# A change to a kernel

A Trainium2 kernel in raw Bass. Each change is traced through the code before it is run; then its result is given, and at the end why.

## The inputs

From the reference program:

~~~python
D_MODEL = 1024
BATCH = 1
SEQ = 512
DEPTH = 1
CTX_LEN = 256
GRID_W = 64
D_MIX = D_MODEL
HEAD_DIM = 64
ATT_HEADS = 8
ATT_KV_HEADS = 2
GQA_GROUP = ATT_HEADS // ATT_KV_HEADS
D_ATT = ATT_HEADS * HEAD_DIM
D_ATT_KV = ATT_KV_HEADS * HEAD_DIM
ATT_SCALE = HEAD_DIM ** -0.5
ROPE_THETA = 10000.0
ROPE_PAIRS = HEAD_DIM // 4
Q_BLOCK = 128
RWKV_HEADS = 8
RWKV_HEAD = 64
D_RWKV = RWKV_HEADS * RWKV_HEAD
D_DECAY_LORA = 64
D_AAA_LORA = 64
D_GATE_LORA = 128
D_RWKV_IN = 3 * D_RWKV + D_DECAY_LORA + D_AAA_LORA + D_GATE_LORA
D_IN = D_ATT + 2 * D_ATT_KV + D_RWKV_IN
ATT_CUTS = (D_ATT, D_ATT + D_ATT_KV, D_ATT + 2 * D_ATT_KV)
RWKV_CUTS = (D_RWKV, 2 * D_RWKV, 3 * D_RWKV, 3 * D_RWKV + D_DECAY_LORA,
             3 * D_RWKV + D_DECAY_LORA + D_AAA_LORA)
N_EXPERTS = 16
CAPACITY_FACTOR = 2
D_EXPERT = D_MODEL
N_MOD = 6
LN_EPS = 1e-5
RMS_EPS = 1e-6
GN_EPS = 64e-5
L2_EPS = 1e-12
ALPHA = (2.0 * DEPTH) ** 0.25
BETA = (8.0 * DEPTH) ** -0.25
DEPTH_2 = 2
N_HEADS_DIL = 6
def setup_inputs(seed=0):
    out = dict(first_inputs(seed))
    for name, value in second_inputs(seed + 1).items():
        if name != "x":
            out[name + "_2"] = value
    return out
def setup_inputs(seed=0):
    import zlib
    import numpy as np
    out = dict(_drawn_inputs(seed))
    spreads = {}
    factors = {'q_gain': 8.0,
     'k_gain': 8.0,
     'decay_up': 8.0,
     'lnx_g': 4.031,
     'lnx_b': 8.0,
     'diff_subln_gain_2': 4.851}
    for name, (base, spread) in spreads.items():
        noise = np.random.default_rng([zlib.crc32(name.encode()), seed]).standard_normal(out[name].shape)
        drawn = base * np.exp(spread * noise) if base else spread * noise
        out[name] = __import__('jax').numpy.asarray(drawn.astype(out[name].dtype))
    for name, factor in factors.items():
        out[name] = (out[name] * factor).astype(out[name].dtype)
    return out
~~~

## The kernel

This version passes the check below. Parts that the changes do not touch are left out, as marked.

~~~python
from contextlib import ExitStack
import math
import numpy as np
import concourse.bass as bass
from concourse import mybir
F32 = mybir.dt.float32
F32R = mybir.dt.float32r
ALU = mybir.AluOpType
ACT = mybir.ActivationFunctionType
AX = mybir.AxisListType
P = 128
D = 1024
KD = D // P
T, TC = 512, 256
NT, NTC = T // P, TC // P
NTA = NT + NTC
NALL = T + TC
# ... lines 18 to 22 left out
NF = FF // P
# ... lines 24 to 26 left out
SLOT = 4096
RING = 4
NEG = -1.0e30
def constants():
    t = np.arange(P)
    ident = np.eye(P, dtype=np.float32)
    cum = np.zeros((2, P, 258), np.float32)
# ... lines 34 to 36 left out
    first = (s <= mid) * 1.0
# ... lines 38 to 40 left out
    cum[0, :, 257] = 1.0 - first[:, 0]
    last = (s >= P - 1 - mid) * 1.0
    cum[1, :, 0:128] = (s >= q) * 1.0 - last
    cum[1, :, 128:256] = (s > q) * 1.0 - last
    cum[1, :, 256] = last[:, 0]
    cum[1, :, 257] = 1.0 - last[:, 0]
# ... lines 47 to 58 stand in the diff
    inv = (np.float32(10000.0) ** (-np.arange(16, dtype=np.float32) / np.float32(16))).astype(np.float32)
    ang = np.stack([pos // 64, pos % 64], -1).astype(np.float32)[:, :, None] * inv
    rope = np.stack([np.cos(ang), np.sin(ang)], 1).reshape(NT, P, 64).transpose(1, 0, 2).astype(np.float32)
    slots = np.tile(np.arange(1, CAP + 1, dtype=np.float32), (P, 1))
    x = np.arange(896)[None, :] - 384
    rel = t[:, None] - x
    mult = np.zeros(rel.shape)
# ... lines 66 to 80 left out
    def past(self, *key):
        lane, n = self.known.get(key, ("pe", 0))
        assert not self.final or key in self.known, key
        return self.sems[lane], n
class Lane:
    def __init__(self, name, engine, sem, marks):
        self.name, self.engine, self.sem, self.marks = name, engine, sem, marks
        self.wait_ge = engine.wait_ge
        self.n = 0
    def did(self, ins, *key):
        self.n += 1
        if key:
            self.marks.now[key] = (self.name, self.n)
    def name_last(self, *key):
        self.marks.now[key] = (self.name, self.n)
    def own(self):
        return self.sem, self.n
def build(nc, a, out, known, final, upto, debug):
    ctx = ExitStack()
    marks = Marks(known, final)
    with ctx:
# ... lines 102 to 117 left out
        banks = ctx.enter_context(nc.psum_tensor("banks", [P, 8, 512], F32))
        used = [0]
        def shaped(ap, shape):
            if len(shape) > 1:
                names = " ".join("abcde"[:len(shape)])
                ap = ap.rearrange(f"p ({names}) -> p {names}", **{k: v for k, v in zip("abcde", shape)})
            return ap
        def region(off, *shape):
            n = int(np.prod(shape))
            if off < RING_WORDS:
                assert off + n <= RING_WORDS, (off, shape)
                return shaped(ring[:, off:off + n], shape)
            assert off + n <= ARENA, (off, shape)
            return shaped(arena[:, off - RING_WORDS:off - RING_WORDS + n], shape)
# ... lines 132 to 135 left out
            def take(self, *shape):
                r = region(self.at, *shape)
                self.at += int(np.prod(shape))
                assert self.at <= self.end, ("arena", self.at, self.end)
                return r
# ... lines 141 to 152 left out
        past = marks.past
        V, S, TE, G = nc.vector, nc.scalar, nc.tensor, nc.gpsimd
        views = {"final_x": None}
        def program(l_):
# ... lines 157 to 198 left out
            def stage(name, fence=True, **fns):
                if me.name == "sp":
                    stages.append(name)
                    return
                fn = fns.get(me.name)
                if fn is not None:
                    if stages and fence:
                        for other in ("pe", "act", "dve", "pool"):
                            me.wait_ge(*past("end", stages[-1], other))
                    fn(me)
                me.name_last("end", name, me.name)
                stages.append(name)
# ... lines 211 to 226 left out
            def products(name, groups, act_extra=None, dve_extra=None, pool_fn=None, units=(), depth=2, fence=True, before=None, presplit=0):
# ... lines 228 to 280 left out
            def copy_out(dst, view=lambda b: b):
                def read(l, bank):
                    if l is act:
                        l.did(S.activation(dst, view(bank), ACT.Copy).then_inc(l.sem, 1))
                    else:
                        l.did(V.tensor_copy(dst, view(bank)).then_inc(l.sem, 1))
# ... lines 287 to 292 left out
            ident = keep.take(P)
# ... lines 294 to 548 left out
                    def read(l, bank, j=j, t0=t0, t1=t1, o=o):
                        if j >= 2 and t0 == 0:
                            l.wait_ge(*past("shifted", j - 2))
                        l.did(S.activation(pb[:, j % 2, t0 + o:t1 + o], bank[:, 0:t1 - t0], ACT.Copy).then_inc(l.sem, 1),
                              "projected", j, t0)
# ... lines 554 to 570 left out
            def attention(name, heads, width, score, val, dst, scale, bufs, bias=None, lam=None, need=(), diags=None):
# ... lines 572 to 593 left out
                def f_pe(l):
                    for k in need:
                        l.wait_ge(*smalls[k])
                    def turn(u):
                        i, h, t = units[u]
                        l.wait_ge(*past(name, "P", u))
                        for g in range((n_key[t] + 3) // 4):
# ... lines 601 to 603 left out
                            for j in range(4 * g, min(4 * g + 4, n_key[t])):
                                turned = banks[:, b, (j - 4 * g) * P:(j - 4 * g + 1) * P]
# ... lines 606 to 611 left out
                            l.did(ins.then_inc(l.sem, 1), name, "turned", u, g)
# ... lines 613 to 635 left out
                            l.did(ins.then_inc(l.sem, 1), name, "S", u)
# ... lines 637 to 640 left out
                def f_dve(l):
                    def finish(u):
# ... lines 643 to 648 left out
                        p1 = sb(u)[:, 0:w]
# ... lines 650 to 662 left out
                                                         op0=ALU.mult, op1=ALU.add).then_inc(l.sem, 1), name, "P", u)
                        else:
                            l.did(V.tensor_scalar(p1, p1, c[:, 4:5], None, ALU.mult).then_inc(l.sem, 1), name, "P", u)
# ... lines 666 to 697 left out
                                               ACT.Copy).then_inc(l.sem, 1), name, "T", u, g)
# ... lines 699 to 721 left out
            def part_two():
                hole = Stack(base.at, base.at + KD * NALL)
# ... lines 724 to 743 left out
                def qk_dve(l):
# ... lines 745 to 777 left out
                    for t in range(NT):
# ... lines 779 to 789 left out
                        l.did(V.tensor_tensor(t2, r3, r4, ALU.add).then_inc(l.sem, 1))
# ... lines 791 to 805 left out
                def qk_pool(l):
                    l.did(G.memset(pad2, 0.0).then_inc(l.sem, 1), "pad2_clear")
                    l.did(G.tensor_copy(wide2, sel[:, 0:1].to_broadcast([P, P])).then_inc(l.sem, 1), "wide2")
                stage("qk_norm", pe=qk_pe, dve=qk_dve, act=qk_act, pool=qk_pool)
                gs = []
                for k in range(4):
                    def read(l, bank, k=k):
                        for h in range(2):
                            hs = slice(64 * h, 64 * h + 64)
                            copy_out(qz[hs, 2 * k + h, :], lambda b, hs=hs: b[hs, :])(l, bank)
# ... lines 816 to 818 left out
                def zero_q(l):
                    for h in range(NH):
                        z = 64 - 64 * (h % 2)
                        l.did(G.memset(qz[z:z + 64, h, :], 0.0).then_inc(l.sem, 1))
# ... lines 823 to 837 left out
            def part_three():
                low = Stack(0, RING * SLOT)
                hole = Stack(base.at, base.at + KD * NALL)
                sft_at = base.at + KD * NALL + 64
                high = after_proj.branch()
                high.at -= NT * 768 + NTC * 256
# ... lines 844 to 856 stand in the diff
                both = lambda v: v.rearrange("p q (x c) -> p q x c", x=3)[:, :, 0::2, :]
                ytm = high.take(NT, 512)
# ... lines 859 to 880 stand in the diff
                kd, bb = pre.take(2, 4, P), pre.take(2, 4, P)
                E1, Em, E0 = pre.take(2, 4, P), pre.take(2, 4, P), pre.take(2, 4, P)
                order = [[4, 5, 0, 1, 2, 3], [5, 4, 3, 2, 1, 0]]
                small("rwkv", [(masks, a["k_gram"].rearrange("d p n -> p d n")),
                               (levm, a["k_lev"].rearrange("d p l n -> p d l n")),
                               (cum, a["k_cum"].rearrange("d p n -> p d n")),
# ... lines 887 to 904 left out
                def gates_pool(l):
                    l.did(G.memset(upd[64:128], 0.0).then_inc(l.sem, 1))
                    l.did(G.memset(upi[0:64], 0.0).then_inc(l.sem, 1))
                stage("rwkv_gates", act=gates, dve=gates_dve, pool=gates_pool)
                gs = []
                for j in range(4):
                    for t0, t1 in ((0, T), (T, NALL)):
                        def read(l, bank, j=j, t0=t0, t1=t1):
                            l.did(V.tensor_scalar(sq[:, j, t0:t1], bank[:, 0:t1 - t0], L2_EPS ** 2, None, ALU.max).then_inc(l.sem, 1),
                                  "kk_squares")
# ... lines 915 to 928 left out
                    l.did(S.activation(sq, sq, ACT.Exp, scale=-0.5).then_inc(l.sem, 1), "kk_over")
                def unit_kk(l):
                    l.wait_ge(*past("kk_over"))
                    l.did(V.tensor_tensor(kkn, kkn, sq, ALU.mult).then_inc(l.sem, 1))
# ... lines 933 to 941 stand in the diff
                    nm = f"rwkv{n}"
                    tok = [slice(order[d][n] * P, order[d][n] * P + P) for d in range(2)]
                    gs = []
                    for d in range(2):
                        def read(l, bank, d=d):
                            l.did(V.tensor_tensor(sw[:, d, :], bank, w0[:, d, :], ALU.add).then_inc(l.sem, 1), nm, "w", d)
                        def read_a(l, bank, d=d):
                            l.did(V.tensor_tensor(aa[:, d], four(bank), col4(26 + 4 * d), ALU.add).then_inc(l.sem, 1), nm, "a_in", d)
                        gs.append({"by": "dve", "read": read, "mms": acc(lambda b: b, [(sft[:, 12, tok[d]], upd[:, d, :])])})
                        gs.append({"by": "dve", "read": read_a, "mms": [
                            ("m", (lambda b, j=j: b[:, j * P:(j + 1) * P]), upi[:, d, j * P:(j + 1) * P], sft[:, 12, tok[d]],
                             True, True) for j in range(4)]})
                    def act_x(l):
                        for d in range(2):
                            l.wait_ge(*past(nm, "w", d))
# ... lines 957 to 966 stand in the diff
                            l.did(V.scalar_tensor_tensor(out=kd[:, d], in0=aa[:, d], scalar=-1.0, in1=col4(18), op0=ALU.add,
                                                         op1=ALU.mult).then_inc(l.sem, 1))
                            l.did(V.tensor_tensor(bb[:, d], kkn[:, :, tok[d]], aa[:, d], ALU.mult).then_inc(l.sem, 1))
# ... lines 970 to 976 stand in the diff
                            l.did(S.activation(E1[:, d], four(bank), ACT.Exp, scale=-DECAY_K).then_inc(l.sem, 1))
                            l.did(S.activation(Em[:, d], four(bank), ACT.Exp, scale=DECAY_K).then_inc(l.sem, 1))
                        def read0(l, bank, d=d):
                            l.did(S.activation(E0[:, d], four(bank), ACT.Exp, scale=-DECAY_K).then_inc(l.sem, 1), nm, "exps", d)
# ... lines 981 to 988 left out
                    def dve_y(l):
                        l.wait_ge(*l.own())
                        for d in range(2):
                            l.wait_ge(*past(nm, "exps", d))
                            qs = slice(4 * d, 4 * d + 4)
# ... lines 994 to 1108 stand in the diff
                    def seq_pe(l):
                        for d in range(2):
                            v = vtm[:, order[d][n]]
                            if n:
                                l.wait_ge(*past(sq_, "state", d))
                            for q in range(4 * d, 4 * d + 4):
                                if n:
                                    TE.matmul(banks[:, d, js(q)], RA[:, q, 0:P], state[:, d, q % 4, :], start=True, stop=False)
                                for h in range(2):
# ... lines 1118 to 1130 stand in the diff
                            l.wait_ge(*past(sq_, "U", d))
                            c = order[d][n]
                            if n < NTA - 1:
                                for q in range(4 * d, 4 * d + 4):
                                    TE.matmul(banks[:, 4 + d, js(q)], BKt[:, q, 0, :], both(U_[:, d])[:, q % 4], start=True, stop=False)
                                    ins = TE.matmul(banks[:, 4 + d, js(q)], BKt[:, q, 1, :], both(vtm[:, c])[:, q % 4],
# ... lines 1137 to 1147 left out
                    def seq_act(l):
                        for d in range(2):
                            l.wait_ge(*past(sq_, "Wmade", d))
                            l.did(S.activation(both(W_[:, d]), of_bank(banks[:, d, :]), ACT.Copy).then_inc(l.sem, 1), sq_, "W", d)
                        for d in range(2):
                            l.wait_ge(*past(sq_, "Umade", d))
                            l.did(S.activation(both(U_[:, d]), of_bank(banks[:, 2 + d, :]), ACT.Copy).then_inc(l.sem, 1), sq_, "U", d)
                    def seq_dve(l):
# ... lines 1156 to 1165 left out
                        for d in range(2):
                            c = order[d][n]
                            if n < NTA - 1:
                                l.wait_ge(*past(sq_, "Smade", d))
                                own = sum_[:, d]
                                if n:
# ... lines 1172 to 1175 left out
                                    l.did(V.tensor_tensor(state[:, d], state[:, d], own, ALU.add).then_inc(l.sem, 1))
                                else:
                                    l.did(V.tensor_tensor(state[:, d], four(banks[:, 4 + d, :]), ones2.unsqueeze(1)
                                                          .to_broadcast([P, 4, P]), ALU.mult).then_inc(l.sem, 1))
                            if c < NT:
                                l.wait_ge(*past(sq_, "Ymade", d))
                                first = order[1 - d].index(c) > n
                                if first:
                                    l.did(V.tensor_copy(ytm[:, c, :], banks[:, 6 + d, :]).then_inc(l.sem, 1))
                                else:
                                    l.did(V.tensor_tensor(ytm[:, c, :], banks[:, 6 + d, :], ytm[:, c, :], ALU.add).then_inc(l.sem, 1))
# ... lines 1187 to 1204 left out
                small("lnx", [(lg, a["lnx_g"].to_broadcast([P, 512])), (lb, a["lnx_b"].to_broadcast([P, 512]))],
                      after="rwkv5seq")
# ... lines 1207 to 1209 left out
                def gn_dve(l):
# ... lines 1211 to 1226 left out
                    pairs = lambda ap: ap.rearrange("p (tq x) c -> p tq x c", x=2)
# ... lines 1228 to 1244 left out
            def part_four():
# ... lines 1246 to 1259 left out
                small("ln1", [(xr, a["x"][0].rearrange("(t p) n -> p t n", p=P)),
                              (g1, a["ln1_g"].to_broadcast([P, D])), (b1, a["ln1_b"].to_broadcast([P, D])),
                              (rw, a["router_w"][0].rearrange("(k p) e -> p k e", p=P)), (slots, a["k_slots"])],
                      after="rwkv5seq")
# ... lines 1264 to 1276 left out
                def out_pe(l):
# ... lines 1278 to 1288 left out
                    def turn(t):
                        l.wait_ge(*past(wt, "xh", t))
                        for hf in range(2):
                            for i in range(4):
                                k = 4 * hf + i
                                ins = TE.transpose(banks[:, 2 * t + hf, i * P:(i + 1) * P], xh[:, t, k * P:(k + 1) * P], ident)
                            l.did(ins.then_inc(l.sem, 1), wt, "turned", t, hf)
# ... lines 1296 to 1514 left out
                            l.did(ins.then_inc(l.sem, 1), ex, "turned", q, hf)
# ... lines 1516 to 1717 left out
                        l.did(ins.then_inc(l.sem, 1), name, "turned", t, hf)
# ... lines 1719 to 1766 left out
                        def add(t):
                            l.wait_ge(*past(name, "ysd", t))
                            l.did(V.reciprocal(ss[:, t:t + 1], ss[:, t:t + 1]).then_inc(l.sem, 1))
                            l.wait_ge(*l.own())
                            l.did(V.scalar_tensor_tensor(out=ytmp[:, t % 2, :], in0=ybank(t), scalar=ss[:, t:t + 1], in1=grow,
                                                         op0=ALU.mult, op1=ALU.mult).then_inc(l.sem, 1))
                            l.wait_ge(*l.own())
                            l.did(V.tensor_tensor(x[:, t, :], x[:, t, :], ytmp[:, t % 2, :], ALU.add).then_inc(l.sem, 1), name, "x", t)
# ... lines 1775 to 1844 left out
                            def first(l, bank, f=f):
                                l.did(S.activation(hid[:, f, :], bank, ACT.Sigmoid).then_inc(l.sem, 1), nm, "sig", f)
                            def read(l, bank, f=f):
                                l.wait_ge(*past(nm, "sig", f))
                                l.did(V.tensor_tensor(hid[:, f, :], bank, hid[:, f, :], ALU.mult).then_inc(l.sem, 1))
# ... lines 1850 to 1960 left out
                            def read(l, bank, i=i):
                                if 10 <= i < 13:
                                    if l is act:
                                        l.did(S.activation(qk[:, i, :], bank, ACT.Copy, scale=HD ** -0.5).then_inc(l.sem, 1))
                                    else:
                                        l.did(V.tensor_scalar(qk[:, i, :], bank, HD ** -0.5, None, ALU.mult).then_inc(l.sem, 1))
                                elif i < 3:
                                    for h in range(2):
                                        hs = slice(64 * h, 64 * h + 64)
                                        copy_out(qz_a(2 * i + h)[hs, :], lambda b, hs=hs: b[hs, :])(l, bank)
                                else:
                                    copy_out(qk[:, i, :])(l, bank)
# ... lines 1973 to 2223 left out
            if me.name == "sp":
# ... lines 2225 to 2231 left out
                for name in debug or ():
                    v = views[name]
                    shape = [v.shape[i] for i in range(len(v.shape))]
                    sends.append((nc.dram_tensor("dbg_" + name, shape, F32, kind="ExternalOutput").ap(), v))
# ... lines 2236 to 2279 left out
~~~

## The check

Each version is built for the chip and then run in the instruction-level simulator with its race detector on. The run must end, and the outputs must be finite and agree with the reference within bounds. A version can fail by a data race, a semaphore race, a deadlock, NaN or inf, wrong values, a read of memory that it has not written, or a refusal by the build. The simulator fills memory that was never written with NaN and refuses most reads of bytes that still belong to an earlier tile. The race detector takes semaphore waits and drains, with what follows from them, as order. Queue order serves between TensorE's matmuls and transposes, except in the row-tile case below; on another engine it does not order a compute instruction's write after an earlier compute instruction's read, whatever the distance. It also counts as data races, when nothing orders them, two engines on one PSUM bank and 32-partition quadrant, reads included; two matmuls from different row tiles of one tiling mode into one bank and quadrant; and two Pool instructions in which different Q7 cores both read or both write the same 16 partitions, the cores being counted from each operand's start partition. A wait on an engine's compute instruction covers its earlier compute instructions. Most reads of SBUF or PSUM bytes last written under another tensor's name are refused, padding included.

## Change 1, to the kernel above

~~~diff
--- before.py
+++ after.py
@@ -47,12 +47,14 @@
     strict = np.stack([(s < q), (s > q)]).astype(np.float32)
     incl = np.stack([(s <= q), (s >= q)]).astype(np.float32)
     gram = np.concatenate([strict, incl, strict, incl], -1)
-    lev = np.zeros((2, P, 7, P), np.float32)
-    for i in range(7):
+    lev = np.zeros((2, P, 5, 32), np.float32)
+    c = s % 32
+    k = np.arange(32)[None, :]
+    for i in range(5):
         n = 1 << i
-        same = (s // (2 * n)) == (q // (2 * n))
-        lev[0, :, i] = same & (s // n < q // n)
-        lev[1, :, i] = same & (s // n > q // n)
+        same = (c // (2 * n)) == (k // (2 * n))
+        lev[0, :, i] = same & (c // n > k // n)
+        lev[1, :, i] = same & (c // n < k // n)
     ones2 = np.kron(np.eye(2), np.ones((64, 64))).astype(np.float32)
     hsel = np.kron(np.eye(2), np.ones((64, 1))).astype(np.float32)
     pos = np.arange(T)
@@ -844,13 +846,15 @@
                 R, K_, V_ = 0, 4, 8
                 CELLS = 8
                 masks = low.take(2, 512)
-                levm = low.take(2, 7, P)
+                levm = low.take(2, 5, 32)
                 cum = low.take(2, 258)
                 ones2 = low.take(P)
                 hsel = low.take(2)
                 w0 = low.take(2, 512)
                 upd, upi = low.take(2, 512), low.take(2, 512)
-                low_cells = [low.take(512) for _ in range(3)]
+                Al = low.take(4, 16, 32)
+                Xp = low.take(16, 32)
+                XTp = low.take(16, 32)
                 big = low.branch()
                 vtm = hole.take(NTA, 4, 192)
                 window = lambda v, q, h: v[:, q % 4, 64 * h:64 * h + 128]
@@ -859,22 +863,22 @@
                 bonus = high.take(NT, 8)
                 kkn = high.take(4, NALL)
                 RA = high.take(CELLS, 256)
-                XT = high.take(CELLS, 2, 256)
+                XTf = high.take(16, P)
+                BK = high.take(CELLS, 2, P)
                 ends = high.take(2, 8)
                 end_old = high.take(2, 4)
                 hop = high.take(2, 4)
                 vdead = Stack(sft_at + V_ * NALL, sft_at + 12 * NALL)
                 BKt = vdead.take(CELLS, 2, P)
                 state = vdead.take(2, 4, P)
-                Am = region(RING * SLOT + 2 * P + 4 * T, CELLS, 2, P)
+                Amf = region(RING * SLOT + 2 * P + 4 * T, 2, 8, P)
                 U_ = region(RING * SLOT + 2 * P + 4 * T, 2, 4, 192)
-                cells_from = hole.at
-                W_ = region(cells_from, 2, 4, 192)
+                W_ = shaped(Al.rearrange("p a b c -> p (a b c)")[:, 0:2 * 4 * 192], (2, 4, 192))
+                Am32, P1s, X64a = (hole.take(512) for _ in range(3))
+                P2s = high.take(512)
+                packed = lambda ap, d: shaped(ap, (16, 32))[:, 8 * d:8 * d + 8, :]
                 sum_at = high.at
-                cell_at = [hole.take(512) for _ in range(3)] + [high.take(512) for _ in range(2)] + low_cells
-                BKz = lambda q, h: cell_at[q][:, h * 256:(h + 1) * 256]
-                P1 = lambda q: cell_at[q][:, 0:256]
-                Al = lambda q: cell_at[q][:, 256:512]
+                lev_sel = stats[:, 192:224]
                 Gm = big.take(CELLS, 2, 512)
                 pre = Stack(big.at - CELLS * 2 * 512)
                 sw, aa = pre.take(2, 512), pre.take(2, 4, P)
@@ -933,9 +937,10 @@
                 def zero_v(l):
                     for t in range(NTA):
                         l.did(G.memset(vtm[:, t, :, 64:128], 0.0).then_inc(l.sem, 1))
+                    l.did(G.memset(XTf, 0.0).then_inc(l.sem, 1))
                 products("rwkv_tm", gs, act_extra=over_norm, dve_extra=unit_kk, pool_fn=zero_v)
-                lm = lambda dd, i: levm[:, dd, i, :].unsqueeze(1).to_broadcast([P, 2, P])
-                idb = ident.unsqueeze(1).to_broadcast([P, 2, P])
+                lm = lambda d, i: levm[:, d, i, :].unsqueeze(1).to_broadcast([P, 8, 32])
+                one = lev_sel.unsqueeze(1).to_broadcast([P, 8, 32])
                 col4 = lambda c: cols[:, c:c + 4].unsqueeze(2).to_broadcast([P, 4, P])
                 four = lambda ap: ap.rearrange("p (j n) -> p j n", j=4)
                 def step(n):
@@ -957,10 +962,6 @@
                             l.did(S.activation(sw[:, d, :], sw[:, d, :], ACT.Sigmoid).then_inc(l.sem, 1), nm, "sw", d)
                             l.wait_ge(*past(nm, "a_in", d))
                             l.did(S.activation(aa[:, d], aa[:, d], ACT.Sigmoid).then_inc(l.sem, 1), nm, "a", d)
-                    def zero_pool(l):
-                        for q in range(CELLS):
-                            for h in range(2):
-                                l.did(G.memset(BKz(q, h)[64 - 64 * h:128 - 64 * h, :], 0.0).then_inc(l.sem, 1), nm, "zeros")
                     def dve_x(l):
                         for d in range(2):
                             l.wait_ge(*past(nm, "a", d))
@@ -970,7 +971,7 @@
                             l.wait_ge(*l.own())
                             l.did(V.scalar_tensor_tensor(out=kd[:, d], in0=kd[:, d], scalar=1.0, in1=sft[:, K_:K_ + 4, tok[d]],
                                                          op0=ALU.add, op1=ALU.mult).then_inc(l.sem, 1))
-                    products(nm + "in", gs, act_extra=act_x, dve_extra=dve_x, pool_fn=zero_pool)
+                    products(nm + "in", gs, act_extra=act_x, dve_extra=dve_x)
                     gs = []
                     for d in range(2):
                         def read1(l, bank, d=d):
@@ -994,115 +995,237 @@
                             l.did(V.scalar_tensor_tensor(out=RA[:, qs, 0:P], in0=E0[:, d], scalar=-1.0, in1=kkn[:, :, tok[d]],
                                                          op0=ALU.mult, op1=ALU.mult).then_inc(l.sem, 1))
                             l.did(V.tensor_tensor(RA[:, qs, P:256], E1[:, d], sft[:, R:R + 4, tok[d]], ALU.mult).then_inc(l.sem, 1))
-                            for j in range(4):
-                                for h in range(2):
-                                    hs = slice(64 * h, 64 * h + 64)
-                                    z = BKz(4 * d + j, h)
-                                    l.did(V.tensor_tensor(z[hs, 0:P], Em[hs, d, j], bb[hs, d, j], ALU.mult).then_inc(l.sem, 1))
-                                    l.did(V.tensor_tensor(z[hs, P:256], Em[hs, d, j], kd[hs, d, j], ALU.mult).then_inc(l.sem, 1),
-                                          nm, "scaled", d)
+                            l.did(V.tensor_tensor(BK[:, qs, 0, :], Em[:, d], bb[:, d], ALU.mult).then_inc(l.sem, 1), nm, "scaled_b", d)
+                            l.did(V.tensor_tensor(BK[:, qs, 1, :], Em[:, d], kd[:, d], ALU.mult).then_inc(l.sem, 1), nm, "scaled", d)
                         l.wait_ge(*past(nm + "cum", "read", 5))
                         l.wait_ge(*l.own())
                     products(nm + "cum", gs, dve_extra=dve_y, fence=False)
-                    gs = []
-                    for q in range(CELLS):
-                        d = q // 4
-                        for h in range(2):
-                            hs = slice(64 * h, 64 * h + 64)
-                            z = BKz(q, h)
-                            def read(l, bank, q=q, h=h, d=d):
-                                l.did(V.tensor_tensor(Gm[:, q, h, :], bank, masks[:, d, :], ALU.mult).then_inc(l.sem, 1), nm, "Gm", q, h)
-                            def turned(l, bank, q=q, h=h):
-                                l.did(S.activation(BKt[:, q, :, 64 * h:64 * h + 64], bank[:, 256:384].rearrange("p (e n) -> p e n", e=2),
-                                                   ACT.Copy).then_inc(l.sem, 1), nm, "BKt", q, h)
-                            def read_A(l, bank, q=q, h=h, d=d):
-                                l.wait_ge(*past(nm, "BKt", q, h))
-                                l.did(V.tensor_tensor(Am[:, q, h], bank[:, 0:P], masks[:, 1 - d, 0:P], ALU.mult).then_inc(l.sem, 1), nm, "Am", q, h)
-                            gs.append({"by": "dve", "read": read,
-                                       "after": [(nm, "scaled", d), (nm, "zeros"), (nm + "cum", "read", 5)] if q % 4 == 0 else [],
-                                       "mms": [
-                                ("m", lambda b: b[:, 0:256], z[:, 0:P], RA[:, q, :], True, True),
-                                ("m", lambda b: b[:, 256:512], z[:, P:256], RA[:, q, :], True, True)]})
-                            gs.append({"by": "dve", "first": ("act", turned), "read": read_A, "mms": [
-                                ("m", lambda b: b[:, 0:P], RA[:, q, 0:P], z[:, 0:P], True, True)] + [
-                                ("t", (lambda b, e=e: b[:, 256 + 64 * e:320 + 64 * e]), z[hs, e * P:(e + 1) * P], ident[hs, hs])
-                                for e in range(2)]})
-                    def first_level(l):
-                        for q in range(CELLS):
-                            d = q // 4
-                            l.wait_ge(*past(nm, "Am", q, 1))
-                            l.did(G.tensor_tensor(XT[:, q, :, 0:P], Gm[:, q, :, 0:P], lm(d, 0), ALU.mult).then_inc(l.sem, 1))
-                            l.did(G.tensor_tensor(XT[:, q, :, P:256], Am[:, q], lm(1 - d, 0), ALU.mult).then_inc(l.sem, 1), nm, "XT0", q)
-                    def add_one(l):
-                        for q in range(CELLS):
-                            l.wait_ge(*past(nm, "XT0", q))
-                            x4 = XT[:, q].rearrange("p h (e n) -> p (h e) n", e=2)
-                            l.did(V.tensor_tensor(x4, x4, ident.unsqueeze(1).to_broadcast([P, 4, P]), ALU.add).then_inc(l.sem, 1),
-                                  nm, "X1", q)
-                    products(nm + "gram", gs, dve_extra=add_one, pool_fn=first_level, fence=False)
-                    lv = nm + "lev"
-                    def lev_pool(l):
-                        for i in range(1, 7):
-                            for q in range(CELLS):
-                                if i > 1:
-                                    l.wait_ge(*past(lv, "P1made", i - 1, q))
-                                l.did(G.tensor_tensor(Al(q).rearrange("p (h n) -> p h n", h=2), Am[:, q],
-                                                      lm(1 - q // 4, i), ALU.mult).then_inc(l.sem, 1), lv, "Al", i, q)
-                    def at(r):
-                        return r // CELLS + 1, r % CELLS
-                    def lev_pe(l):
-                        def second(i, q):
-                            l.wait_ge(*past(lv, "P1", i, q))
-                            r = (i - 1) * CELLS + q
-                            if r >= 4:
-                                l.wait_ge(*past(lv, "XT", *at(r - 4)))
-                            b = banks[:, 4 + r % 4, :]
+                    co = nm + "core"
+                    LEVELS = (1, 2, 3, 4)
+                    halves64 = (slice(0, 64), slice(64, P))
+                    quad = lambda b: slice(32 * b, 32 * b + 32)
+                    first = lambda d, b: 2 * b + d
+                    second = lambda d, b: 2 * b + 1 - d
+                    cols_of = lambda bank, g: bank[:, (g % 8) * 32:(g % 8) * 32 + 32]
+                    lower, upper = (lambda d: banks[:, 4 + d, :]), (lambda d: banks[:, 6 + d, :])
+                    of_gram = {1: (2,), 2: (3,), 3: (4,), 4: (5,), 5: (6,), 6: (7,)}
+                    def core_pe(l):
+                        def own_products(d):
+                            l.wait_ge(*past(nm, "scaled_b", d))
+                            for j in range(4):
+                                q = 4 * d + j
+                                for h, hs in enumerate(halves64):
+                                    ins = TE.matmul(banks[:, 2 * d + h, j * P:(j + 1) * P], RA[hs, q, 0:P], BK[hs, q, 0, :],
+                                                    start=True, stop=True)
+                            l.did(ins.then_inc(l.sem, 1), co, "Am_made", d)
+                        def gram(q):
+                            l.wait_ge(*past(nm, "scaled", q // 4))
+                            l.wait_ge(*(past(co, "Gm", q - 2, 1) if q >= 2 else past(co, "Amf", q, 1)))
+                            for e in range(2):
+                                for h, hs in enumerate(halves64):
+                                    ins = TE.matmul(banks[:, 2 * (q % 2) + h, 256 * e:256 * e + 256], BK[hs, q, e, :], RA[hs, q, :],
+                                                    start=True, stop=True)
+                            l.did(ins.then_inc(l.sem, 1), co, "gram", q)
+                        def level_p(i, d):
+                            l.wait_ge(*past(co, "Al", i, d))
+                            l.wait_ge(*past(co, "XT", i - 1, d))
+                            for g in range(8 * d, 8 * d + 8):
+                                for b in range(4):
+                                    ins = TE.matmul(cols_of(lower(d), g)[quad(b)], Al[quad(b), i - 1, g, :], XTp[quad(b), g, :],
+                                                    start=True, stop=True, tile_position=(32 * b, 32 * b))
+                            l.did(ins.then_inc(l.sem, 1), co, "P1_made", i, d)
+                        def level_x(i, d):
+                            l.wait_ge(*past(co, "P1", i, d))
+                            for g in range(8 * d, 8 * d + 8):
+                                for b in range(4):
+                                    ins = TE.matmul(cols_of(upper(d), g)[quad(b)], packed(P1s, d)[quad(b), g % 8, :], Xp[quad(b), g, :],
+                                                    start=True, stop=True, tile_position=(32 * b, 32 * b))
+                            l.did(ins.then_inc(l.sem, 1), co, "X_made", i, d)
+                        def pair_p(d):
+                            l.wait_ge(*past(co, "XT", 4, d))
+                            for g in range(8 * d, 8 * d + 8):
+                                for b in range(2):
+                                    f, s_ = first(d, b), second(d, b)
+                                    ins = TE.matmul(cols_of(lower(d), g)[quad(f)], Amf[quad(s_), d, g % 8, quad(f)],
+                                                    XTf[quad(s_), g, quad(s_)], start=True, stop=True, tile_position=(32 * s_, 32 * f))
+                            l.did(ins.then_inc(l.sem, 1), co, "P1_made", 5, d)
+                        def pair_x(d):
+                            l.wait_ge(*past(co, "P1", 5, d))
+                            for g in range(8 * d, 8 * d + 8):
+                                for b in range(2):
+                                    f, s_ = first(d, b), second(d, b)
+                                    p1 = packed(P1s, d)[quad(f), g % 8, :]
+                                    ins = TE.matmul(cols_of(upper(d), g)[quad(f)], Xp[quad(f), g, :], p1, start=True, stop=True,
+                                                    tile_position=(32 * f, 32 * f))
+                                    if b == d:
+                                        ins = TE.matmul(cols_of(upper(d), g)[quad(s_)], p1, Xp[quad(f), g, :], start=True, stop=True,
+                                                        tile_position=(32 * f, 32 * s_))
+                            l.did(ins.then_inc(l.sem, 1), co, "X_made", 5, d)
+                        def whole_p(d):
+                            fs, ss_ = halves64[d], halves64[1 - d]
+                            l.wait_ge(*past(co, "XT64", d))
+                            l.wait_ge(*past(co, "X64", d))
+                            for g in range(8):
+                                ins = TE.matmul(lower(d)[fs, g * 64:g * 64 + 64], Amf[ss_, d, g, fs], XTf[ss_, 8 * d + g, ss_],
+                                                start=True, stop=True, tile_position=(64 - 64 * d, 64 * d))
+                            l.did(ins.then_inc(l.sem, 1), co, "P2_made", d)
+                        def whole_x(d):
+                            fs = halves64[d]
+                            l.wait_ge(*past(co, "P2", d))
+                            for g in range(8):
+                                ins = TE.matmul(upper(d)[fs, g * 64:g * 64 + 64], X64a[fs, g * 64:g * 64 + 64], P2s[fs, g * 64:g * 64 + 64],
+                                                start=True, stop=True, tile_position=(64 * d, 64 * d))
+                            l.did(ins.then_inc(l.sem, 1), co, "XT_made", d)
+                        def turn(u):
                             for h in range(2):
-                                p1 = P1(q)[:, h * P:(h + 1) * P]
-                                tt = XT[:, q, h, P:256]
-                                ins = TE.matmul(b[:, h * 256:h * 256 + P], tt, p1, start=True, stop=True)
-                                if i < 6:
-                                    ins = TE.matmul(b[:, h * 256 + P:h * 256 + 256], p1, tt, start=True, stop=True)
-                            l.did(ins.then_inc(l.sem, 1), lv, "XTmade", i, q)
-                        for i in range(1, 7):
-                            for q in range(CELLS):
-                                l.wait_ge(*past(lv, "Al", i, q))
-                                if i > 1:
-                                    l.wait_ge(*past(lv, "XT", i - 1, q))
-                                else:
-                                    l.wait_ge(*past(nm, "X1", q))
-                                r = (i - 1) * CELLS + q
-                                if r >= 4:
-                                    l.wait_ge(*past(lv, "P1", *at(r - 4)))
-                                b = banks[:, r % 4, :]
-                                for h in range(2):
-                                    ins = TE.matmul(b[:, h * P:(h + 1) * P], Al(q)[:, h * P:(h + 1) * P], XT[:, q, h, 0:P],
-                                                    start=True, stop=True)
-                                l.did(ins.then_inc(l.sem, 1), lv, "P1made", i, q)
-                                if q >= 3:
-                                    second(i, q - 3)
-                            for q in range(CELLS - 3, CELLS):
-                                second(i, q)
-                    def lev_act(l):
-                        for i in range(1, 7):
-                            for q in range(CELLS):
-                                l.wait_ge(*past(lv, "P1made", i, q))
-                                if i > 1:
-                                    l.wait_ge(*past(lv, "XTmade", i - 1, q))
-                                l.did(S.activation(P1(q), banks[:, ((i - 1) * CELLS + q) % 4, 0:256], ACT.Copy).then_inc(l.sem, 1), lv, "P1", i, q)
-                    def lev_dve(l):
-                        for i in range(1, 7):
-                            for q in range(CELLS):
-                                l.wait_ge(*past(lv, "XTmade", i, q))
-                                b = banks[:, 4 + ((i - 1) * CELLS + q) % 4, :].rearrange("p (h n) -> p h n", h=2)
-                                w = 256 if i < 6 else P
-                                l.did(V.tensor_tensor(XT[:, q, :, 0:w], b[:, :, 0:w], XT[:, q, :, 0:w], ALU.add).then_inc(l.sem, 1), lv, "XT", i, q)
-                    stage(lv, fence=False, pe=lev_pe, act=lev_act, dve=lev_dve, pool=lev_pool)
+                                l.wait_ge(*past(co, "Gm", 6 + u, h))
+                            for c in range(2):
+                                for q2 in range(2):
+                                    for e in range(2):
+                                        ins = TE.transpose(banks[:, 2 * u + c, (2 * q2 + e) * P:(2 * q2 + e + 1) * P],
+                                                           BK[:, 4 * u + 2 * c + q2, e, :], ident)
+                            l.did(ins.then_inc(l.sem, 1), co, "turned", u)
+                        l.wait_ge(*past(nm + "cum", "read", 5))
+                        own_products(0)
+                        own_products(1)
+                        gram(0)
+                        gram(1)
+                        for i in LEVELS:
+                            level_p(i, 0)
+                            level_p(i, 1)
+                            for q in of_gram[i]:
+                                gram(q)
+                            level_x(i, 0)
+                            level_x(i, 1)
+                        pair_p(0)
+                        pair_p(1)
+                        for q in of_gram[5]:
+                            gram(q)
+                        pair_x(0)
+                        pair_x(1)
+                        for q in of_gram[6]:
+                            gram(q)
+                        whole_p(0)
+                        whole_p(1)
+                        turn(0)
+                        whole_x(0)
+                        whole_x(1)
+                        turn(1)
+                    def core_act(l):
+                        def own_parts(d):
+                            for h in range(2):
+                                l.wait_ge(*past(co, "Am_made", d))
+                                l.did(S.activation(Amf[:, d, 4 * h:4 * h + 4, :], four(banks[:, 2 * d + h, :]), ACT.Copy).then_inc(l.sem, 1),
+                                      co, "Amf", d, h)
+                            l.wait_ge(*l.own())
+                            for b in range(4):
+                                l.did(S.activation(packed(Am32, d)[quad(b)], Amf[quad(b), d, :, quad(b)], ACT.Copy).then_inc(l.sem, 1))
+                            l.name_last(co, "Am32", d)
+                        def p1(i, d):
+                            l.wait_ge(*past(co, "P1_made", i, d))
+                            l.did(S.activation(packed(P1s, d), lower(d)[:, 0:256].rearrange("p (g n) -> p g n", n=32), ACT.Copy)
+                                  .then_inc(l.sem, 1), co, "P1", i, d)
+                        own_parts(0)
+                        own_parts(1)
+                        for i in LEVELS:
+                            for d in range(2):
+                                p1(i, d)
+                        for d in range(2):
+                            l.wait_ge(*past(co, "X", 4, d))
+                            for b in (2 * d, 2 * d + 1):
+                                l.did(S.activation(shaped(X64a, (8, 64))[quad(b), :, 32 * (b % 2):32 * (b % 2) + 32], packed_x(d)[quad(b)],
+                                                   ACT.Copy).then_inc(l.sem, 1))
+                            p1(5, d)
+                        for d in range(2):
+                            f, s_ = first(d, d), second(d, d)
+                            l.wait_ge(*past(co, "XT64", d))
+                            l.did(S.activation(shaped(X64a, (8, 64))[quad(s_), :, 32 * (f % 2):32 * (f % 2) + 32],
+                                               upper(d)[quad(s_), 0:256].rearrange("p (g n) -> p g n", n=32), ACT.Copy)
+                                  .then_inc(l.sem, 1), co, "X64", d)
+                        for d in range(2):
+                            fs = halves64[d]
+                            l.wait_ge(*past(co, "P2_made", d))
+                            l.did(S.activation(P2s[fs], lower(d)[fs], ACT.Copy).then_inc(l.sem, 1), co, "P2", d)
+                        for u in range(2):
+                            l.wait_ge(*past(co, "turned", u))
+                            for c in range(2):
+                                l.did(S.activation(BKt[:, 4 * u + 2 * c:4 * u + 2 * c + 2].rearrange("p q e n -> p (q e n)"),
+                                                   banks[:, 2 * u + c, :], ACT.Copy).then_inc(l.sem, 1), co, "BKt", u)
+                    packed_x = lambda d: Xp[:, 8 * d:8 * d + 8, :]
+                    def core_dve(l):
+                        def gm(q, h):
+                            l.wait_ge(*past(co, "gram", q))
+                            l.did(V.tensor_tensor(Gm[:, q, h, :], banks[:, 2 * (q % 2) + h, :], masks[:, q // 4, :], ALU.mult)
+                                  .then_inc(l.sem, 1), co, "Gm", q, h)
+                        def turned(i, d):
+                            l.wait_ge(*l.own())
+                            if i < 4:
+                                l.did(V.transpose(XTp[:, 8 * d:8 * d + 8, :].rearrange("p g n -> p (g n)"),
+                                                  packed_x(d).rearrange("p g n -> p (g n)")).then_inc(l.sem, 1), co, "XT", i, d)
+                            else:
+                                for b in range(4):
+                                    l.did(V.transpose(XTf[quad(b), 8 * d:8 * d + 8, quad(b)], packed_x(d)[quad(b)]).then_inc(l.sem, 1),
+                                          co, "XT", i, d)
+                        def begin(d):
+                            l.wait_ge(*past(co, "Am32", d))
+                            l.did(V.tensor_tensor(packed_x(d), packed(Am32, d), lm(d, 0), ALU.mult).then_inc(l.sem, 1))
+                            l.wait_ge(*l.own())
+                            l.did(V.tensor_tensor(packed_x(d), packed_x(d), one, ALU.add).then_inc(l.sem, 1), co, "X", 0, d)
+                            turned(0, d)
+                        def add(i, d):
+                            l.wait_ge(*past(co, "X_made", i, d))
+                            l.did(V.tensor_tensor(packed_x(d), upper(d)[:, 0:256].rearrange("p (g n) -> p g n", n=32), packed_x(d), ALU.add)
+                                  .then_inc(l.sem, 1), co, "X", i, d)
+                            turned(i, d)
+                        def pairs(d):
+                            l.wait_ge(*past(co, "X_made", 5, d))
+                            for b in range(2):
+                                f, s_ = first(d, b), second(d, b)
+                                l.did(V.tensor_copy(XTf[quad(f), 8 * d:8 * d + 8, quad(s_)],
+                                                    upper(d)[quad(f), 0:256].rearrange("p (g n) -> p g n", n=32)).then_inc(l.sem, 1),
+                                      co, "XT64", d)
+                        def wholes(d):
+                            fs, ss_ = halves64[d], halves64[1 - d]
+                            l.wait_ge(*past(co, "XT_made", d))
+                            l.did(V.tensor_copy(XTf[fs, 8 * d:8 * d + 8, ss_], upper(d)[fs].rearrange("p (g n) -> p g n", n=64))
+                                  .then_inc(l.sem, 1), co, "XTf", d)
+                        begin(0)
+                        gm(0, 0)
+                        begin(1)
+                        gm(0, 1)
+                        gm(1, 0)
+                        gm(1, 1)
+                        for i in LEVELS:
+                            add(i, 0)
+                            for q in of_gram[i]:
+                                gm(q, 0)
+                            add(i, 1)
+                            for q in of_gram[i]:
+                                gm(q, 1)
+                        pairs(0)
+                        for q in of_gram[5]:
+                            gm(q, 0)
+                        pairs(1)
+                        for q in of_gram[5]:
+                            gm(q, 1)
+                        for q in of_gram[6]:
+                            gm(q, 0)
+                            gm(q, 1)
+                        wholes(0)
+                        wholes(1)
+                    def core_pool(l):
+                        for d in range(2):
+                            l.wait_ge(*past(co, "Am32", d))
+                            for i in LEVELS:
+                                l.did(G.tensor_tensor(Al[:, i - 1, 8 * d:8 * d + 8, :], packed(Am32, d), lm(d, i), ALU.mult)
+                                      .then_inc(l.sem, 1), co, "Al", i, d)
+                    stage(co, fence=False, pe=core_pe, act=core_act, dve=core_dve, pool=core_pool)
                     sq_ = nm + "seq"
                     js = lambda q: slice((q % 4) * P, (q % 4 + 1) * P)
                     of_bank = lambda b: b.rearrange("p (q x c) -> p q x c", q=4, x=2)
                     def seq_pool(l):
-                        l.wait_ge(*past(lv, "XTmade", 6, CELLS - 1))
+                        for d in range(2):
+                            l.wait_ge(*past(co, "P2_made", d))
                         for d in range(2):
                             for v in (W_, U_):
                                 l.did(G.memset(v[:, d, :, 64:128], 0.0).then_inc(l.sem, 1), sq_, "zeros", d)
@@ -1118,13 +1241,13 @@
                                     ins = TE.matmul(banks[:, d, js(q)], Gm[:, q, h, 256:384], window(v, q, h),
                                                     start=(n == 0 and h == 0), stop=(h == 1))
                             l.did(ins.then_inc(l.sem, 1), sq_, "Wmade", d)
-                        l.wait_ge(*past(lv, "XT", 6, CELLS - 1))
                         for d in range(2):
+                            l.wait_ge(*past(co, "XTf", d))
                             l.wait_ge(*past(sq_, "zeros", d))
                             l.wait_ge(*past(sq_, "W", d))
                             for q in range(4 * d, 4 * d + 4):
                                 for h in range(2):
-                                    ins = TE.matmul(banks[:, 2 + d, js(q)], XT[:, q, h, 0:P], window(W_[:, d], q, h),
+                                    ins = TE.matmul(banks[:, 2 + d, js(q)], XTf[:, 8 * d + 4 * h + q % 4, :], window(W_[:, d], q, h),
                                                     start=(h == 0), stop=(h == 1))
                             l.did(ins.then_inc(l.sem, 1), sq_, "Umade", d)
                         for d in range(2):
~~~

### Trace

1. The diff in order.
- Constants: `lev` goes from `[2,P,7,P]` to `[2,P,5,32]`, with block-local indices `c = s % 32` and `k`.
- Layout: `levm` shrinks. `low_cells` give way to `Al`, `Xp`, `XTp`. `XT` becomes `XTf` and `BK`. `Am` becomes `Amf` at the same place, where `U_` overlays it. `W_` now overlays `Al`. `Am32`, `P1s`, `X64a` take 3*512 words of `hole`. `P2s` takes 512 of `high`. `lev_sel = stats[:, 192:224]`.
- `zero_v`: adds a memset of `XTf`; `one` replaces `idb`.
- `zero_pool` is removed, with the key `zeros` of `nm`. `dve_y` writes `BK` whole, with a new key `scaled_b`.
- The gram and level stages become one stage `co` with PE, ACT, DVE and Pool parts, on banks 0-7.
- `seq_pool` waits on `P2_made`; `seq_pe` waits on `XTf` and reads it.

2. Space in `low` (limit 16384 words): 1024 + 320 + 516 + 128 + 2 + 1024 + 1024 + 1024 = 5062. Adding `Al` 2048, `Xp` 512 and `XTp` 512 gives 8134, and `Gm` 8192 gives 16326. It fits with 58 words left. `hole` holds KD*NALL = 6144; `vtm` is 6*4*192 = 4608 and three 512s make 6144 exactly. In `high`, `sum_at` now follows `P2s`; the line that uses it is left out, so no total is formed.

3. Does `Gm` overwrite live `pre` data? `pre` starts where `Gm` starts, at 8134. `gm(0,0)` overwrites `sw`. DVE ran `dve_y` first, with `l.wait_ge(*past(nm + "cum", "read", 5))` and `l.wait_ge(*l.own())` at its end, so its own reads and the products that used `sw` are finished. Closed.

4. Banks 0-3. `own_products(d)` writes banks 2d+h, rows 0-63 for h=0 and 64-127 for h=1, so row tiles never share a bank. `gram(0)` reuses banks 0,1 after `Amf 0,1`; `gram(1)` reuses 2,3 after `Amf 1,1`. For q=4 the wait is `Gm 2,1`, and for q=7 it is `Gm 5,1`. `turn(u)` waits for `Gm 6+u` with both h. Each reuse follows the reader of that bank.

5. Could the queues block each other? DVE runs begin(0), gm(0,0), begin(1), gm(0,1), gm(1,*), add(1,0), gm(2,0), add(1,1), gm(2,1). PE runs gram(2) between level_p(1,*) and level_x(1,*), and it needs only `Gm 0,1`, which is ahead of add(1,0). At i=3, gram(4) needs `Gm 2,1`, issued at i=1. Last, gram(7) needs `Gm 5,1`, issued at i=4, and whole_p needs `XT64`, issued before gm(7,*). No cycle appears.

6. Levels, banks 4-7. level_p uses position (32b,32b), so each row tile writes its own quadrant of bank 4+d. The Trainium skill's PSUM page places the row-tile collision on one bank and quadrant; here quadrants differ. In pair_p, quadrant f is written from rows s_, where level_p(4) wrote from rows f; `XT 4` stands between them, behind the earlier copies. In pair_x, quadrant s_ gets a product from rows f, and `P1 5` lies between it and level_x(4). whole_x reuses `upper(d)` after `P2`, which ACT issues after its `X64` read, itself after `XT64`. No collision.

7. Arithmetic of a level. P1 = Al^T XT = (X A)^T, and level_x gives P1^T X = X A X, added to X. For d=0, `Am` has rows t and columns s, and `c // n > k // n` keeps the lower part. Heads index g = 4h+j in `Amf` and 8d+4h+q%4 in the U product. These agree.

8. Who writes `lev_sel`? `begin` adds `one = lev_sel` to the masked level, so it must hold the 32-wide identity repeated down the partitions. The diff adds no writer of `stats[:, 192:224]`. The lines that fill `stats` are left out, so this stays open.

9. Are all bytes of `XTf` defined? Blocks on the diagonal come from the transposes at i=4, quad(f) x quad(s_) from `pairs`, fs x ss_ from `wholes`. The opposite triangle is never written by these, but `l.did(G.memset(XTf, 0.0)` gives zeros, and the next fenced stage orders that memset before the first step. Closed.

10. Are all bytes of `X64a` defined in the same sense? whole_x reads `X64a[fs, g * 64:g * 64 + 64]` as its stationary operand: 64 partitions by all 64 columns. Writers for d=0: b=0 writes quad 0, columns 0-31; b=1 writes quad 1, columns 32-63; then with f=0, s_=1 the `X64` copy writes quad 1, columns 0-31. Quad 0, columns 32-63 receives nothing. For d=1: b=2 writes quad 2, columns 0-31; b=3 writes quad 3, columns 32-63; f=3, s_=2 writes quad 2, columns 32-63. Quad 3, columns 0-31 receives nothing.

11. Must those blocks be zero? out[m,n] = sum over k of X64a[k,m] * P2s[k,n], which should be X11^T A21^T X22^T. X11 for d=0 is lower triangular, so rows 0-31, columns 32-63 must be zero; any value there is multiplied into rows 32-63 of the result. For d=1 the mirrored block matters likewise.

12. Does any printed line clear them? `zero_v` clears `vtm` middles and `XTf` only. `zero_pool`, which is removed, cleared halves of the old cells, not this name. `gates_pool` clears `upd`, `upi`; `seq_pool` clears middles of `W_` and `U_`, which now lie in `Al` and over `Amf`. `X64a` is words 5632-6143 of `hole`, the arena range that part two also carves as its `hole`. It therefore most plausibly holds finite leftovers of earlier stages, under the same arena tensor. Each step repeats the same partial writes, so the leftover persists through all six steps.

13. Consequence: `wholes` copies the contaminated product into `XTf[fs, ..., ss_]`, U reads all of `XTf`, and U feeds the state and Y. This holds on every schedule.

14. Overlays: W_ memsets wait for `P2_made` of both d, after every level_p read of `Al`; U_ memsets likewise follow whole_p's read of `Amf`. ACT writes W_ after `Wmade`, later on PE. Closed.

15. Weighing: no race or cycle was found. The unfilled block of `X64a` is certain and sits in the stationary operand, with finite leftovers the likely content. That points to finite wrong values. NaN or a refused read would most likely come from bytes nobody ever wrote, in `hole` or in `lev_sel`, the refused read also from bytes last written under another tensor's name; a refusal for space in `high` is less likely still. The forecast is wrong values.

Verdict before the run: it gives wrong values (chance of passing: 7 in 100).

### Result

The version failed with a data race.

~~~text
PsumBankConflict: PSUM bank conflict (core 0): PE WRITE(banks) and the earlier Activation READ(banks) both use PSUM bank 0, partitions 0-31, and nothing orders them: the earlier instruction is Activation instruction #283 and engine PE is only synchronized with Activation instructions through #282.
Prior Instruction I-20402 : ACT Activation wait:S[pe_results]>=258 out=[dt.float32@arena_set+19112:[[36824, 128], [1, 512]]] in=[dt.float32@banks_set:[[4096, 128], [1, 512]], 0, 1, 0] func=ActivationFunctionType.Copy  update:S[act_results]++1
Current Instruction I-3376 :  PE Matmult out=[dt.float32@banks_set:[[4096, 128], [1, 128]]] in=[dt.float32@arena_set+9832:[[36824, 128], [1, 128]], dt.float32@ring_set+8390:[[16384, 128], [1, 128]]] start_tensor_calc=True stop_tensor_calc=False tile_size=(128, 128) tile_position=(0, 0) 
~~~

## Trying a fix

PE's `Matmult` into bank 0 is the first write of `seq_pe`: its operand `ring_set+8390` is `Gm` at 8134 plus 256. ACT's #283 reads all 512 words of bank 0 in `core_act`, the `BKt` copy of u=0, c=0; PE has seen only #282. `turn(0)` put those transposes in banks 0 and 1, and at n=0 `seq_pe` waits for nothing before writing them. The new transposes set this off. PE must wait for `BKt`, 0, whose last mark covers both banks; the later `W` wait covers banks 2 and 3. Steps 10 and 11 hold as well: two blocks of `X64a` need zeros, and the removed `zero_pool` worked on those words in the fenced stage. No printed line writes the values of `lev_sel`; `ident` has the needed blocks.

~~~diff
--- before.py
+++ after.py
@@ -879,5 +879,4 @@
                 packed = lambda ap, d: shaped(ap, (16, 32))[:, 8 * d:8 * d + 8, :]
                 sum_at = high.at
-                lev_sel = stats[:, 192:224]
                 Gm = big.take(CELLS, 2, 512)
                 pre = Stack(big.at - CELLS * 2 * 512)
@@ -941,5 +940,4 @@
                 products("rwkv_tm", gs, act_extra=over_norm, dve_extra=unit_kk, pool_fn=zero_v)
                 lm = lambda d, i: levm[:, d, i, :].unsqueeze(1).to_broadcast([P, 8, 32])
-                one = lev_sel.unsqueeze(1).to_broadcast([P, 8, 32])
                 col4 = lambda c: cols[:, c:c + 4].unsqueeze(2).to_broadcast([P, 4, P])
                 four = lambda ap: ap.rearrange("p (j n) -> p j n", j=4)
@@ -972,5 +970,7 @@
                             l.did(V.scalar_tensor_tensor(out=kd[:, d], in0=kd[:, d], scalar=1.0, in1=sft[:, K_:K_ + 4, tok[d]],
                                                          op0=ALU.add, op1=ALU.mult).then_inc(l.sem, 1))
-                    products(nm + "in", gs, act_extra=act_x, dve_extra=dve_x)
+                    def clear_x64(l):
+                        l.did(G.memset(X64a, 0.0).then_inc(l.sem, 1))
+                    products(nm + "in", gs, act_extra=act_x, dve_extra=dve_x, pool_fn=clear_x64)
                     gs = []
                     for d in range(2):
@@ -1171,5 +1171,8 @@
                             l.did(V.tensor_tensor(packed_x(d), packed(Am32, d), lm(d, 0), ALU.mult).then_inc(l.sem, 1))
                             l.wait_ge(*l.own())
-                            l.did(V.tensor_tensor(packed_x(d), packed_x(d), one, ALU.add).then_inc(l.sem, 1), co, "X", 0, d)
+                            for b in range(4):
+                                eye = ident[quad(b), quad(b)].unsqueeze(1).to_broadcast([32, 8, 32])
+                                l.did(V.tensor_tensor(packed_x(d)[quad(b)], packed_x(d)[quad(b)], eye, ALU.add).then_inc(l.sem, 1),
+                                      co, "X", 0, d)
                             turned(0, d)
                         def add(i, d):
@@ -1231,4 +1234,5 @@
                                 l.did(G.memset(v[:, d, :, 64:128], 0.0).then_inc(l.sem, 1), sq_, "zeros", d)
                     def seq_pe(l):
+                        l.wait_ge(*past(co, "BKt", 0))
                         for d in range(2):
                             v = vtm[:, order[d][n]]
~~~

The wait puts both bank reads before the first sequence matmul and closes no cycle, since the copies need only `turn(0)`. The clear reaches ACT's writes through `Al`, PE and DVE, so the stationary blocks are zero without a race. Four adds of `ident` blocks give the same sum on aligned quadrants. The open risk is `sum_at`, which now follows `P2s` and may reach a live neighbour in left-out lines. A pass is more likely than not. Chance of passing: 66 in 100.

The patched version passed the check.

The run confirms that the wait orders the bank reads and that the values agree, with `sum_at` after `P2s`; the patched version was not run on a chip. It cures the race. The copies of `BKt`, 0 wait directly for `turn(0)` alone, but they also stand in ACT's queue behind its `P2` copies, which need `whole_p`; PE issues both before the new wait, so there is still no cycle. The clear of `X64a` is repeated in six steps, though the printed lines never fill the two blocks, so one clear would likely do. The four adds no longer read `lev_sel`, and no run tested that hunk or the clear alone.

## Why change 1 failed

The rule is in the check, and the Trainium skill's PSUM page agrees: a TensorE write and a ScalarE read on one bank and quadrant at once raise `PSUM_COLLISION` and mostly return wrong data. A chip is exposed too; overlap there is not run.

Before the change, `second` in `lev_pe` waited `past(lv, "P1", i, q)` up to the last q, so PE had already waited for ACT's reads of banks 0-3.

The trace in hindsight. Step 4 went wrong: "Each reuse follows the reader of that bank." It followed banks 0-3 only as far as `turn(u)` and never asked who writes them next. The `state` wait in `seq_pe` stands under `if n:`, and even there it would not name this step's copies. Step 15's "No race or cycle was found" falls with it.

Steps 10 to 13 named a second fault: two blocks of `X64a` are never written. The block count is right, and the patched version clears them. What those blocks alone would do is not run, so the forecast of finite wrong values stays untested. Step 8's `lev_sel` is not tested by the patched version, which no longer reads it. The sums in step 2 recount, and the message's word in the ring confirms where `Gm` starts.

To carry over. When a change replaces the stage before an unfenced one, list each engine's last access to each PSUM bank and quadrant in the new stage, and find the wait, direct or through other engines, by which another engine's first access there in the next stage follows it.
